# TensorE issue order of the two head sets in the chunked RWKV stage schedule

A Trainium2 kernel in raw Bass, reviewed for correctness before it was run.

## The reference

~~~python
import jax, jax.numpy as jnp
from jax import lax
import numpy as np
D_MODEL = 1024
BATCH = 1
SEQ = 128
DEPTH = 1
DEC_BATCH = 1
DEC_SEQ = 512
PAST_LEN = 256
GRID_W = 64
N_HEADS = 8
KV_HEADS = 2
Q_PER_KV = N_HEADS // KV_HEADS
HEAD_DIM = 64
ATTN_WIDTH = N_HEADS * HEAD_DIM
KV_WIDTH = KV_HEADS * HEAD_DIM
Q_BLOCK = 128
ROPE_THETA = 10000.0
ROPE_PAIRS = HEAD_DIM // 4
R_HEADS = 8
R_HEAD_DIM = 64
R_WIDTH = R_HEADS * R_HEAD_DIM
DECAY_RANK = 64
ICLR_RANK = 64
GATE_RANK = 128
R_IN_WIDTH = 3 * R_WIDTH + DECAY_RANK + ICLR_RANK + GATE_RANK
IN_WIDTH = ATTN_WIDTH + 2 * KV_WIDTH + R_IN_WIDTH + 2 * D_MODEL
D_FF = 2816
N_MOD = 6
NORM_EPS = 1e-6
GN_EPS = 64e-5
DECAY_OFFSET = 0.5
kernel_name = "hybrid_dit_attn_rwkv7_prefix_step"
def _rmsnorm(x, g):
    xf = x.astype(jnp.float32)
    y = xf * lax.rsqrt(jnp.mean(xf * xf, axis=-1, keepdims=True) + NORM_EPS)
    return (y * g.astype(jnp.float32)).astype(x.dtype)
def _modulate(h, shift, scale):
    return h * (1 + scale[:, None, :]) + shift[:, None, :]
def _dwconv3(x, w):
    xp = jnp.pad(x, ((0, 0), (1, 1), (0, 0)))
    return xp[:, :-2] * w[0] + xp[:, 1:-1] * w[1] + xp[:, 2:] * w[2]
def _axial_rope_tables(rows):
    row = jnp.repeat(jnp.arange(rows), GRID_W).astype(jnp.float32)
    col = jnp.tile(jnp.arange(GRID_W), rows).astype(jnp.float32)
    inv = 1.0 / (ROPE_THETA ** (jnp.arange(ROPE_PAIRS, dtype=jnp.float32) / ROPE_PAIRS))
    ang = jnp.concatenate([row[:, None] * inv, col[:, None] * inv], axis=-1)
    return jnp.cos(ang), jnp.sin(ang)
def _apply_rope(x, cos, sin):
    x1, x2 = jnp.split(x, 2, axis=-1)
    cos = cos.astype(x.dtype)
    sin = sin.astype(x.dtype)
    return jnp.concatenate([x1 * cos - x2 * sin, x2 * cos + x1 * sin], axis=-1)
def _block_attention(q, k, v):
    b, h, t, d = q.shape
    nb = t // Q_BLOCK
    qb = jnp.moveaxis(q.reshape(b, KV_HEADS, Q_PER_KV, nb, Q_BLOCK, d), 3, 0)
    scale = d ** -0.5
    def one_block(qblk):
        s = jnp.einsum("bkgqd,bkld->bkgql", qblk, k).astype(jnp.float32) * scale
        p = jax.nn.softmax(s, axis=-1).astype(v.dtype)
        return jnp.einsum("bkgql,bkld->bkgqd", p, v)
    o = lax.map(one_block, qb)
    o = jnp.moveaxis(o, 0, 3).reshape(b, h, t, d)
    return o.transpose(0, 2, 1, 3).reshape(b, t, h * d)
def _wkv7_scan(r, w, k, v, kk, a, s0, reverse):
    def step(s, inp):
        r_t, w_t, k_t, v_t, kk_t, a_t = inp
        sa = jnp.einsum("bhvk,bhk->bhv", s, -kk_t)
        s = (s * w_t[:, :, None, :] + sa[..., None] * (kk_t * a_t)[:, :, None, :]
             + v_t[..., None] * k_t[:, :, None, :])
        return s, jnp.einsum("bhvk,bhk->bhv", s, r_t)
    xs = tuple(jnp.moveaxis(z, 1, 0) for z in (r, w, k, v, kk, a))
    s_final, ys = lax.scan(step, s0, xs, reverse=reverse)
    return jnp.moveaxis(ys, 0, 1), s_final
def _rwkv7_bidir(u, p, s0):
    b, t, _ = u.shape
    f32 = jnp.float32
    u = _dwconv3(u, p["rwkv_conv"])
    splits = np.cumsum([R_WIDTH, R_WIDTH, R_WIDTH, DECAY_RANK, ICLR_RANK]).tolist()
    r, k, v, wd, ad, gd = jnp.split(u, splits, axis=-1)
    def heads(z):
        return z.reshape(b, t, R_HEADS, R_HEAD_DIM).astype(f32)
    rh, kh, vh = heads(r), heads(k), heads(v)
    kk = heads(k * p["rwkv_k_k"])
    kk = kk * lax.rsqrt(jnp.sum(kk * kk, axis=-1, keepdims=True) + 1e-12)
    ka = p["rwkv_k_a"].reshape(R_HEADS, R_HEAD_DIM).astype(f32)
    r_k = p["rwkv_r_k"].astype(f32)
    wd_t = jnp.tanh(wd)
    ys, bonus, finals = [], [], []
    for d, reverse in enumerate((False, True)):
        logw = -jax.nn.softplus(-(p["rwkv_w0"][d] + wd_t @ p["rwkv_w2"][d])) - DECAY_OFFSET
        w = jnp.exp(-jnp.exp(heads(logw)))
        a = jax.nn.sigmoid(heads(p["rwkv_a0"][d] + ad @ p["rwkv_a2"][d]))
        kd = kh * (1 + (a - 1) * ka)
        y, s_fin = _wkv7_scan(rh, w, kd, vh, kk, a, s0[:, d].astype(f32), reverse)
        ys.append(y)
        bonus.append(jnp.sum(rh * kd * r_k, axis=-1, keepdims=True) * vh)
        finals.append(s_fin)
    y = ys[0] + ys[1]
    mu = jnp.mean(y, axis=-1, keepdims=True)
    var = jnp.mean(jnp.square(y - mu), axis=-1, keepdims=True)
    y = ((y - mu) * lax.rsqrt(var + GN_EPS)).reshape(b, t, R_WIDTH)
    y = (y * p["rwkv_ln_g"].astype(f32) + p["rwkv_ln_b"].astype(f32)
         + (bonus[0] + bonus[1]).reshape(b, t, R_WIDTH))
    g = jax.nn.sigmoid(gd) @ p["rwkv_g2"]
    return y.astype(u.dtype) * g, jnp.stack(finals, axis=1)
def _layer(x, mod, p, rope, ctx_k, ctx_v, s0):
    b, t, _ = x.shape
    shift1, scale1, gate1, shift2, scale2, gate2 = jnp.split(mod, N_MOD, axis=-1)
    h = _modulate(_rmsnorm(x, p["norm1_g"]), shift1, scale1)
    proj = h @ p["w_in"]
    splits = np.cumsum([ATTN_WIDTH, KV_WIDTH, KV_WIDTH, R_IN_WIDTH, D_MODEL]).tolist()
    q, k, v, u, ga, gr = jnp.split(proj, splits, axis=-1)
    q = _rmsnorm(q.reshape(b, t, N_HEADS, HEAD_DIM), p["q_norm_g"]).transpose(0, 2, 1, 3)
    k = _rmsnorm(k.reshape(b, t, KV_HEADS, HEAD_DIM), p["k_norm_g"]).transpose(0, 2, 1, 3)
    v = v.reshape(b, t, KV_HEADS, HEAD_DIM).transpose(0, 2, 1, 3)
    if rope is None:
        keys, vals = k, v
    else:
        cos, sin = rope
        q = _apply_rope(q, cos, sin)
        keys = jnp.concatenate([_apply_rope(k, cos, sin), ctx_k.astype(k.dtype)], axis=2)
        vals = jnp.concatenate([v, ctx_v.astype(v.dtype)], axis=2)
    attn_o = _block_attention(q, keys, vals)
    rwkv_o, s_final = _rwkv7_bidir(u, p, s0)
    merged = (jax.nn.sigmoid(ga) * (attn_o @ p["w_attn_br"])
              + jax.nn.sigmoid(gr) * (rwkv_o @ p["w_rwkv_br"]))
    x = x + gate1[:, None, :] * (merged @ p["w_out"])
    h2 = _modulate(_rmsnorm(x, p["norm2_g"]), shift2, scale2)
    up = _dwconv3(h2 @ p["ffn_up"], p["ffn_conv"])
    up_u, up_g = jnp.split(up, 2, axis=-1)
    x = x + gate2[:, None, :] * ((jax.nn.silu(up_g) * up_u) @ p["ffn_down"])
    return x, k, v, s_final
def setup_inputs(seed: int = 0) -> dict:
    key = jax.random.key(seed)
    ks = jax.random.split(key, 40)
    nrm = jax.random.normal
    f32 = jnp.float32
    L = DEPTH
    conv_base = jnp.array([0.3, 1.0, 0.3], dtype=f32)[:, None]
    return {
        "x_prompt": nrm(ks[0], (BATCH, SEQ, D_MODEL), f32),
        "x_sample": nrm(ks[1], (DEC_BATCH, DEC_SEQ, D_MODEL), f32),
        "cache_k": nrm(ks[2], (DEC_BATCH, L, KV_HEADS, PAST_LEN, HEAD_DIM), f32),
        "cache_v": nrm(ks[3], (DEC_BATCH, L, KV_HEADS, PAST_LEN, HEAD_DIM), f32),
        "state_rwkv": 0.5 * nrm(ks[4], (DEC_BATCH, L, 2, R_HEADS, R_HEAD_DIM, R_HEAD_DIM), f32),
        "c": nrm(ks[5], (DEC_BATCH, D_MODEL), f32),
        "c_ctx": nrm(ks[6], (D_MODEL,), f32),
        "w_ada": 0.5 * D_MODEL ** -0.5 * nrm(ks[7], (L, D_MODEL, N_MOD * D_MODEL), f32),
        "b_ada": 0.02 * nrm(ks[8], (L, N_MOD * D_MODEL), f32),
        "norm1_g": 1.0 + 0.02 * nrm(ks[9], (L, D_MODEL), f32),
        "w_in": D_MODEL ** -0.5 * nrm(ks[10], (L, D_MODEL, IN_WIDTH), f32),
        "q_norm_g": 1.0 + 0.02 * nrm(ks[11], (L, HEAD_DIM), f32),
        "k_norm_g": 1.0 + 0.02 * nrm(ks[12], (L, HEAD_DIM), f32),
        "rwkv_conv": conv_base + 0.1 * nrm(ks[13], (L, 3, R_IN_WIDTH), f32),
        "rwkv_w0": 1.5 * nrm(ks[14], (L, 2, R_WIDTH), f32) - 1.5,
        "rwkv_w2": 0.5 * DECAY_RANK ** -0.5 * nrm(ks[15], (L, 2, DECAY_RANK, R_WIDTH), f32),
        "rwkv_a0": 0.5 * nrm(ks[16], (L, 2, R_WIDTH), f32),
        "rwkv_a2": 0.5 * ICLR_RANK ** -0.5 * nrm(ks[17], (L, 2, ICLR_RANK, R_WIDTH), f32),
        "rwkv_g2": GATE_RANK ** -0.5 * nrm(ks[18], (L, GATE_RANK, R_WIDTH), f32),
        "rwkv_k_k": 1.0 + 0.1 * nrm(ks[19], (L, R_WIDTH), f32),
        "rwkv_k_a": 1.0 + 0.1 * nrm(ks[20], (L, R_WIDTH), f32),
        "rwkv_r_k": 0.1 * nrm(ks[21], (L, R_HEADS, R_HEAD_DIM), f32),
        "rwkv_ln_g": 1.0 + 0.02 * nrm(ks[22], (L, R_WIDTH), f32),
        "rwkv_ln_b": 0.02 * nrm(ks[23], (L, R_WIDTH), f32),
        "w_attn_br": ATTN_WIDTH ** -0.5 * nrm(ks[24], (L, ATTN_WIDTH, D_MODEL), f32),
        "w_rwkv_br": R_WIDTH ** -0.5 * nrm(ks[25], (L, R_WIDTH, D_MODEL), f32),
        "w_out": D_MODEL ** -0.5 * nrm(ks[26], (L, D_MODEL, D_MODEL), f32),
        "norm2_g": 1.0 + 0.02 * nrm(ks[27], (L, D_MODEL), f32),
        "ffn_up": D_MODEL ** -0.5 * nrm(ks[28], (L, D_MODEL, 2 * D_FF), f32),
        "ffn_conv": conv_base + 0.1 * nrm(ks[29], (L, 3, 2 * D_FF), f32),
        "ffn_down": D_FF ** -0.5 * nrm(ks[30], (L, D_FF, D_MODEL), f32),
        "final_norm_g": 1.0 + 0.02 * nrm(ks[31], (D_MODEL,), f32),
    }
def reference(x_prompt, x_sample, cache_k, cache_v, state_rwkv, c, c_ctx,
              w_ada, b_ada, norm1_g, w_in, q_norm_g, k_norm_g, rwkv_conv,
              rwkv_w0, rwkv_w2, rwkv_a0, rwkv_a2, rwkv_g2, rwkv_k_k, rwkv_k_a,
              rwkv_r_k, rwkv_ln_g, rwkv_ln_b, w_attn_br, w_rwkv_br, w_out,
              norm2_g, ffn_up, ffn_conv, ffn_down, final_norm_g):
    rows = x_sample.shape[1] // GRID_W
    rope = _axial_rope_tables(rows)
    s_zero = jnp.zeros((x_prompt.shape[0], 2, R_HEADS, R_HEAD_DIM, R_HEAD_DIM), jnp.float32)
    xp, xs = x_prompt, x_sample
    new_k, new_v, new_s = [], [], []
    for l in range(DEPTH):
        p = {
            "norm1_g": norm1_g[l], "w_in": w_in[l], "q_norm_g": q_norm_g[l],
            "k_norm_g": k_norm_g[l], "rwkv_conv": rwkv_conv[l], "rwkv_w0": rwkv_w0[l],
            "rwkv_w2": rwkv_w2[l], "rwkv_a0": rwkv_a0[l], "rwkv_a2": rwkv_a2[l],
            "rwkv_g2": rwkv_g2[l], "rwkv_k_k": rwkv_k_k[l], "rwkv_k_a": rwkv_k_a[l],
            "rwkv_r_k": rwkv_r_k[l], "rwkv_ln_g": rwkv_ln_g[l], "rwkv_ln_b": rwkv_ln_b[l],
            "w_attn_br": w_attn_br[l], "w_rwkv_br": w_rwkv_br[l], "w_out": w_out[l],
            "norm2_g": norm2_g[l], "ffn_up": ffn_up[l], "ffn_conv": ffn_conv[l],
            "ffn_down": ffn_down[l],
        }
        mod_ctx = (jax.nn.silu(c_ctx) @ w_ada[l] + b_ada[l])[None, :]
        mod_lat = jax.nn.silu(c) @ w_ada[l] + b_ada[l]
        xp, k_ctx, v_ctx, s_ctx = _layer(xp, mod_ctx, p, None, None, None, s_zero)
        new_k.append(k_ctx)
        new_v.append(v_ctx)
        new_s.append(s_ctx)
        xs, _, _, _ = _layer(xs, mod_lat, p, rope, cache_k[:, l], cache_v[:, l], state_rwkv[:, l])
    y_prompt = _rmsnorm(xp, final_norm_g)
    y_sample = _rmsnorm(xs, final_norm_g)
    new_cache_k = jnp.stack(new_k, axis=1)
    new_cache_v = jnp.stack(new_v, axis=1)
    new_state_rwkv = jnp.stack(new_s, axis=1)
    return (y_prompt, y_sample, new_cache_k, new_cache_v, new_state_rwkv)
_drawn_inputs = setup_inputs
def setup_inputs(seed=0):
    import zlib
    import numpy as np
    out = dict(_drawn_inputs(seed))
    spreads = {}
    factors = {'cache_k': 8.0,
     'cache_v': 8.0,
     'state_rwkv': 8.0,
     'q_norm_g': 8.0,
     'k_norm_g': 9.377,
     'rwkv_ln_g': 24.825,
     'rwkv_ln_b': 22.585,
     'norm2_g': 7.935,
     'final_norm_g': 8.353}
    for name, (base, spread) in spreads.items():
        noise = np.random.default_rng([zlib.crc32(name.encode()), seed]).standard_normal(out[name].shape)
        drawn = base * np.exp(spread * noise) if base else spread * noise
        out[name] = __import__('jax').numpy.asarray(drawn.astype(out[name].dtype))
    for name, factor in factors.items():
        out[name] = (out[name] * factor).astype(out[name].dtype)
    return out
~~~

## The kernel before

This version passed the check below.

Parts that the change does not touch are left out, as marked.

~~~python
from contextlib import ExitStack
import numpy as np
import concourse.bass as bass
from concourse import mybir
ALU = mybir.AluOpType
ACT = mybir.ActivationFunctionType
F32 = mybir.dt.float32
F32R = mybir.dt.float32r
I32 = mybir.dt.int32
AX = mybir.AxisListType.X
ds = bass.ds
P = 128
D = 1024
KD = D // P
T = 640
LAT, CTX = 512, 128
TP = 644
L0, C0 = 1, 514
HALF = TP // 2
FLAT = 512 - HALF
NT = T // P
NU = 14
FF = 22
NBLK_U, NBLK_Q, NBLK_G = 7, 3, 8
BLK_BR = NBLK_U + NBLK_Q + NBLK_G
BLK_OUT = BLK_BR + 4
BLK_UP = BLK_OUT + 4
NBLK = BLK_UP + FF
WEL = KD * 256
LEVELS = (2, 4, 8, 16)
CH = 64
QK = 2 * 2 * 768 + 2 * 4 * LAT
QA = QK + 2 * P + 7 * 2 * 192
NC = T // CH
NG = 5
EHALF = float(np.exp(-0.5)) / 2
UNITS = (4, 0, 1, 2, 3)
EPS, GN_EPS = 1e-6, 64e-5
ADA_EARLY = 4
# ... lines 40 to 55 left out
def constants():
# ... lines 57 to 88 left out
    col = np.tile(np.arange(64), LAT // 64).astype(f32)
# ... lines 90 to 112 left out
def build(nc, io):
# ... lines 114 to 119 left out
    u_s = nc.dram_tensor("u_scratch", [12, P, T], F32, kind="Internal").ap()
    gate_s = nc.dram_tensor("gate_scratch", [KD, P, 2, TP], F32, kind="Internal").ap()
    qa_s = nc.dram_tensor("attention_scratch", [P, QA], F32, kind="Internal").ap()
    qc_s = nc.dram_tensor("context_q_scratch", [P, 4, CTX], F32, kind="Internal").ap()
    br_s = nc.dram_tensor("branch_scratch", [2, P, TP], F32, kind="Internal").ap()
# ... lines 125 to 134 left out
    def sem(name):
        return ctx.enter_context(nc.semaphore(name))
    ps = ctx.enter_context(nc.psum_tensor("ps", [P, 8, 512], F32))
# ... lines 138 to 157 left out
    common = ring_at = spot[0]
    whi, wlo = zip(*[[sb(f"{name}{s}", [P, WEL], F32R) for name in ("whi", "wlo")] for s in range(2)])
    ring_half = ring_at + 8 * WEL
    after_ring = spot[0]
# ... lines 162 to 188 left out
    def attention_inputs(at, name):
        spot[0] = at
        qa = sb(f"attention_inputs{name}", [P, QA])
        edges = [0, 3072, 5120, 7168, 7424, QA]
        k, q0, q1, kc, v = (qa[:, a:b] for a, b in zip(edges, edges[1:]))
        kst = k.bitcast(F32R).rearrange("p (a g n) -> p a g n", a=2, g=2)
        qst = [q.bitcast(F32R).rearrange("p (j n) -> p j n", j=4) for q in (q0, q1)]
# ... lines 196 to 246 left out
    ESIZE = NC * (CH + 1)
# ... lines 248 to 326 left out
    def cc(name, n=P):
        return con[:, CC[name]:CC[name] + n]
    ident, sel, blk1, rotm = cc("ident"), cc("sel", 2), cc("blk"), cc("rot")
    i64 = cc("i64", CH)
    mar = cc("mar", 4 * CH).rearrange("p (d n) -> p d n", d=2)
    near = cc("near", 2 * CH).bitcast(I32).rearrange("p (d n) -> p d n", d=2)
    lev = cc("lev", len(LEVELS) * 2 * CH).bitcast(I32).rearrange("p (l d n) -> p l d n", l=len(LEVELS), d=2)
    last = cc("last", 2 * CH).bitcast(I32).rearrange("p (d n) -> p d n", d=2)
    reset, cosT, sinT = cc("reset", T), cc("cos", LAT), cc("sin", LAT)
    def pc(name, i=0, n=1):
        return par[:, ds(PC[name] + i, n)]
    def halves(ap, n=TP):
        return ap[:, 0:HALF], ap[:, HALF:n]
    def out_halves(b, n=TP):
        at = b * 512 + FLAT
        return psf[:, at:at + HALF], psf[:, at + HALF:at + n]
    def tile(b, n=TP):
        return psf[:, b * 512 + FLAT:b * 512 + FLAT + n]
    def by_chunk(ap):
        return ap.rearrange("p (t n) -> p t n", t=NC)
    def steps_of(ap, n=2):
        return ap.rearrange("p (d q n) -> p d q n", d=2, q=n)
    par_ld, con_ld, sel_ld, x_ld = sem("par_loaded"), sem("constants_loaded"), sem("selection_loaded"), sem("x_loaded")
    ada_ld = [sem(f"ada_loaded{s}") for s in range(ADA_EARLY)]
    w_ld = [sem(f"weights_loaded{s}") for s in range(2)]
    hi_done, lo_done = sem("weights_hi_split"), sem("weights_lo_split")
    tile_done, tile_evac = sem("product_tile_done"), sem("product_tile_read")
    conv_done = sem("convolved")
    sq_done, sqa_done, sq_used, rs_done = sem("squares_ready"), sem("squares_added"), sem("squares_summed"), sem("rsqrt_ready")
    hh_done = sem("modulated_hi")
    xr_done, hf_done, h_done = sem("normalized"), sem("modulated"), sem("modulated_split")
    ctanh_done, silu_done = sem("silu_tanh"), sem("silu_ready")
    ada_done, row_done, modt_done = sem("mod_row_product"), sem("mod_row_copied"), sem("mod_turned")
    mod_done, setup_done = sem("mod_ready"), sem("derived_ready")
    dve, act, pool = sem("vector_steps"), sem("scalar_steps"), sem("pool_steps")
    barrier = sem("phase_over")
    u_st = [sem(f"u_stored{s}") for s in range(2)]
    g_st = [sem(f"gates_stored{s}") for s in range(2)]
    kv_st = sem("new_kv_stored")
    cache_ld, qa_st, qa_ld = sem("cache_loaded"), [sem(f"attention_inputs_stored{s}") for s in range(2)], sem("attention_inputs_loaded")
    asq_done, ass_done, arn_done, aqn_done, arot_done, arot_used, aq_done = (
        sem("q_squares"), sem("q_square_sums"), sem("q_rsqrt"), sem("q_normed"), sem("q_rotated"), sem("q_rotated_read"),
        sem("q_roped"))
    vt_done, vt_copied, ones_set = sem("v_turned"), sem("v_copied"), sem("ones_beside_v")
    qst_done, row_s_done, max_done, diag_done = sem("qk_parts"), sem("row_scores"), sem("score_max"), sem("max_on_diagonal")
    rexp_done, lnd_done, lse_done, lse_turned, lse_rows, q2_ld = (
        sem("row_exponentials"), sem("denominator_logs"), sem("lse_columns_set"), sem("lse_turned"), sem("lse_rows_set"),
        sem("q_again_loaded"))
    q2_zero, c_rows_done = sem("zeros_below_q"), sem("context_row_scores")
    st_done, exp_done, pv_done, rden_done, o_copied = (
        sem("key_scores"), sem("exponentials"), sem("values_added"), sem("denominators_inverted"), sem("heads_out_copied"))
    rw_ld = [[sem(f"rwkv_loaded{it}_{s}") for s in range(2)] for it in range(2)]
    low_done = sem("decay_gate_inputs")
    prep_read = sem("prep_products_read")
    pe_prep, ac_prep, dv_prep = sem("prep_products"), sem("prep_scalar"), sem("prep_vector")
    pe_g = [sem(f"chunk_products{s}") for s in range(2)]
    dv_g = [sem(f"chunk_vector{s}") for s in range(2)]
    ac_g = [sem(f"chunk_scalar{s}") for s in range(2)]
    po_g = [sem(f"chunk_levels{s}") for s in range(2)]
    sl_done = sem("first_states")
    pe_vt, vt_turned = [sem(f"values_turned{s}") for s in range(2)], [sem(f"values_copied{s}") for s in range(2)]
    pe_e = [sem(f"epilogue_products{s}") for s in range(2)]
    dv_e = [sem(f"epilogue_vector{s}") for s in range(2)]
    ac_e = [sem(f"epilogue_scalar{s}") for s in range(2)]
    ln_done, ex_done = sem("variance_log"), [sem(f"decays_ready{s}") for s in range(2)]
    rwo_done, kf_done, b_made = sem("rwkv_out"), sem("key_factor"), sem("kk_times_rate")
    rw_st = [sem(f"rwkv_stored{s}") for s in range(2)]
    ns_st = [sem(f"state_stored{s}") for s in range(2)]
    b_ld = [sem(f"rwkv_again_loaded{s}") for s in range(2)]
    pads_set, half_hi = sem("branch_pads_zero"), sem("half_of_branch_weights_hi")
    gl_ld = [sem(f"gates_loaded{s}") for s in range(2)]
    b_hi, b_lo = sem("branch_hi"), sem("branch_lo")
    mf_done, m_hi, m_lo = sem("merged"), sem("merged_hi"), sem("merged_lo")
    x1_ld = sem("x_again_loaded")
    tg_done, act_done = sem("gate_tanh"), sem("ffn_activated")
    wd_ld = [sem(f"down_loaded{s}") for s in range(2)]
    d_hi, d_lo, d_used, d_evac = sem("down_hi"), sem("down_lo"), sem("down_used"), sem("down_read")
    ysq_done, yacc_done, ysum_done = sem("y_squares"), sem("y_squares_added"), sem("y_squares_summed")
    yo_done, y_st = sem("y_ready"), [sem(f"y_stored{s}") for s in range(2)]
    block = ctx.enter_context(nc.Block())
    def phase_over(eng, n):
        eng.drain().then_inc(barrier, 1)
        eng.wait_ge(barrier, 4 * n)
    LAGGED = ("P0", "U0", "S0", "Y0", "P1", "U1", "S1", "Y1")
    PE_ST = ["KB", "P0", "U0", "S0", "H1", "Y0", "G1", "H2", "P1", "G2", "U1", "H3", "S1", "G3", "H4", "Y1", "G4", "H5", "TR",
             "G5", "KA"]
    DV_ST = ["AB", "R0", "T0", "S0", "C1", "C2", "S1", "C3", "Y1", "C4", "V5", "AK"]
    AC_ST = ["P0", "U0", "H1", "H2", "P1", "U1", "H3", "H4", "Y1", "H5", "TR"]
    PO_ST = ["R0"]
    ADDED = (0, 3, 4)
    def in_order(names):
        for r in range(NG + 1):
            for name in names:
                g = r - (name in LAGGED)
                none = name == "S1" and g == NG - 1 or name == "Y1" and (
                    names is DV_ST and g not in ADDED or names is AC_ST and g in ADDED[1:])
                if 0 <= g < NG and not none:
                    yield g, name
    def paired(names):
        return [(g, name, s) for g, name in in_order(names) for s in range(2)]
    COUNT = {}
    for names in (PE_ST, DV_ST, AC_ST, PO_ST):
        COUNT[id(names)] = {stage: n + 1 for n, stage in enumerate(in_order(names))}
    def at_stage(names, it, g, name):
        count = COUNT[id(names)]
        return it * len(count) + count[g, name]
    def tile_of(g, d):
        return NT - 1 if g == 0 else g - 1 if d == 0 else NG - 1 - g
    def chunk_of(g, d, q):
        return 2 * tile_of(g, d) + (q if d == 0 else 1 - q)
    def head_ticks(z):
        return range(4 + 26 * z // 12, 4 + 26 * (z + 1) // 12)
    def row_buffer(n):
        at = 1024 * ((n + 1) % 3)
        return psf[:, at:at + 768]
    def place_of(g, d):
        return d if tile_of(g, 0) <= tile_of(g, 1) else 1 - d
    def columns_of(s, first, second, n=1):
        return ex[s][:, first:second + 1:second - first].unsqueeze(2).broadcast_to([P, 2, CH])
    @block.sync
    def _(sp):
        sp.dma_start(par[:, :], par_d).then_inc(par_ld, 16)
        turn = CC["blk"]
        sp.dma_start(con[:, 0:turn], con_d[:, 0:turn]).then_inc(sel_ld, 16)
        sp.dma_start(xT[:, :, :], x_d).then_inc(x_ld, 16)
        for n in range(ADA_EARLY):
            sp.dma_start(adaw[n][:, :, :], wada_d[n]).then_inc(ada_ld[n], 16)
        for s in range(2):
            sp.dma_start(raw[s][:, :], wblk_d[s]).then_inc(w_ld[s], 16)
        sp.dma_start(con[:, turn:], con_d[:, turn:]).then_inc(con_ld, 16)
        with sp.Fori(1, BLK_BR // 2) as i:
            for s in range(2):
                sp.wait_ge(hi_done, 2 * i + s - 1)
                sp.wait_ge(lo_done, 2 * i + s - 1)
                sp.dma_start(raw[s][:, :], wblk_d[2 * i + s]).then_inc(w_ld[s], 16)
        sp.wait_ge(tile_done, 2 * BLK_BR)
        sp.wait_ge(qa_st[0], 16)
        sp.wait_ge(qa_st[1], 32)
        sp.dma_start(qa_used[:, :], qa_s).then_inc(qa_ld, 16)
        sp.dma_start(qc[:, :, :], qc_s).then_inc(qa_ld, 16)
        for p in range(2):
            sp.dma_start(q2f[p][0:64], qa_s[0:64, 3072 + 2048 * p:5120 + 2048 * p].rearrange("p (j n) -> p j n", j=4))\
                .then_inc(q2_ld, 16)
        u_of = u_s.rearrange("(j h) p n -> h p j n", j=3)
        for it in range(2):
            for s in range(2):
                sp.wait_ge(dv_g[s], at_stage(DV_ST, it, 0, "S1"))
                sp.dma_start(ns_d[2 * it + s], stf[s][:, :, :]).then_inc(ns_st[s], 16)
            if it == 0:
                for s in range(2):
                    sp.wait_ge(rwo_done, s + 1)
                    sp.dma_start(br_s[s], rwo[s][:, :]).then_inc(rw_st[s], 16)
                    sp.dma_start(hpw[s][:, :], hpw_d[2 + s]).then_inc(rw_ld[1][s], 16)
                    sp.dma_start(uc[s][:, :, :], u_of[2 + s]).then_inc(rw_ld[1][s], 16)
                sp.wait_ge(barrier, 12)
                sp.dma_start(raw[1][:, :], wblk_d[BLK_BR + 1]).then_inc(w_ld[1], 16)
                sp.wait_ge(b_lo, 4)
                sp.dma_start(raw[0][:, :], wblk_d[BLK_BR]).then_inc(w_ld[0], 16)
        def next_raw(b):
            sp.wait_ge(hi_done, b - 1)
            sp.wait_ge(lo_done, b - 1)
            sp.dma_start(raw[b % 2][:, :], wblk_d[b]).then_inc(w_ld[b % 2], 16)
        def next_ada(n):
            if n == 5:
                sp.wait_ge(b_lo, 8)
                sp.wait_ge(tile_done, 2 * BLK_OUT)
            elif n > 5:
                sp.wait_ge(ada_done, n - 1)
            sp.dma_start(adl[n % 2][:, :, :], wada_d[n]).then_inc(ada_ld[n % 2], 16)
        sp.wait_ge(rwo_done, 4)
        next_ada(4)
        for b in range(BLK_BR + 2, BLK_OUT + 2):
            next_raw(b)
        next_ada(5)
        next_ada(6)
        next_ada(7)
        for n in range(8, 12):
            next_raw(BLK_OUT + n - 6)
            next_ada(n)
        with sp.Fori(BLK_UP // 2 + 1, NBLK // 2) as i:
            for s in range(2):
                sp.wait_ge(hi_done, 2 * i + s - 1)
                sp.wait_ge(lo_done, 2 * i + s - 1)
                sp.dma_start(raw[s][:, :], wblk_d[2 * i + s]).then_inc(w_ld[s], 16)
        for s in range(2):
            sp.wait_ge(hi_done, NBLK - 1 + s)
            sp.wait_ge(lo_done, NBLK - 1 + s)
            sp.dma_start(raw[s][:, 0:512], wdn_d[s]).then_inc(wd_ld[s], 16)
        with sp.Fori(1, FF) as i:
            for s in range(2):
                sp.wait_ge(d_hi, 2 * i + s - 1)
                sp.wait_ge(d_lo, 2 * i + s - 1)
                sp.dma_start(raw[s][:, 0:512], wdn_d[2 * i + s]).then_inc(wd_ld[s], 16)
        for k in range(KD):
            sp.wait_ge(yo_done, k + 1)
            sp.dma_start(y_d[k], yout[k][:, :]).then_inc(y_st[k % 2], 16)
        for s in range(2):
            sp.wait_ge(y_st[s], 16 * KD // 2)
            sp.wait_ge(ns_st[s], 32)
    @block.gpsimd
    def _(gp):
# ... lines 528 to 555 left out
        def presets(it, groups=range(NG)):
            for g, name, s in paired(PO_ST):
                if g not in groups:
                    continue
                if g >= 2:
                    gp.wait_ge(pe_g[s], at_stage(PE_ST, it, g - 2, "U1"))
                gp.tensor_copy(rm[s][g % 2][:, :, :, :].rearrange("p d q n -> p (d q) n"),
                               i64.unsqueeze(1).broadcast_to([P, 4, CH])).then_inc(po_g[s], 1)
# ... lines 564 to 589 left out
        gp.wait_ge(b_lo, 4)
        gp.wait_ge(pe_g[0], at_stage(PE_ST, 1, NG - 1, "Y1"))
        for f in range(KD):
            if f >= 2:
# ... lines 594 to 600 left out
    def _(pe):
        def dense_tile(s, j, ks, xh, xl, outs, width, stop=True):
            for n, k in enumerate(ks):
                hi = whi[s][:, k * width + j * P:k * width + j * P + P]
                lo = wlo[s][:, k * width + j * P:k * width + j * P + P]
                first, last = n == 0, n == len(ks) - 1
                for w, x in ((hi, xl[n]), (lo, xh[n]), (hi, xh[n])):
                    for o, v in zip(outs, halves(x)):
                        mm = pe.matmul(o, w, v, start=first, stop=last and w is hi and x is xh[n])
                    first = False
            return mm
        def dense_block(b, s, xh, xl, then=None):
# ... lines 613 to 620 left out
        def dense_first(b, rows, xh, xl):
            pe.wait_ge(lo_done, b + 1)
            pe.wait_ge(hi_done, b + 1)
            for k in range(KD):
                pe.wait_ge(h_done, rows + k + 1)
                for j in range(2):
                    hi = whi[b % 2][:, k * 256 + j * P:k * 256 + j * P + P]
                    lo = wlo[b % 2][:, k * 256 + j * P:k * 256 + j * P + P]
                    for q, (w, x) in enumerate(((hi, xl[k]), (lo, xh[k]), (hi, xh[k]))):
                        for o, v in zip(out_halves(2 * j), halves(x)):
                            mm = pe.matmul(o, w, v, start=k == 0 and q == 0, stop=k == KD - 1 and q == 2)
                    if k == KD - 1:
# ... lines 633 to 640 left out
        def ada_late(n):
            ada_block(n + 1, 0, adl[n % 2], (ada_ld[n % 2], 16 * ((n - 4) // 2) + 32), 4)
        def square_sum(x, outs, first, last):
            for o, v in zip(outs, halves(x)):
                mm = pe.matmul(o, onesr[:, :].bitcast(F32), v, start=first, stop=last)
            return mm
        def x1_squares(k):
# ... lines 648 to 695 left out
        def chunk_stage(it, g, name, s):
# ... lines 697 to 706 left out
            def state(n):
                return smid[s] if g == 0 else si[s][(2 * g - 2 + n) % 2]
            first = g == 0 and q == 0
            if name in ("KB", "KA"):
                if name == "KA":
# ... lines 712 to 730 left out
                        for n, src in enumerate((bt[s], kt[s])):
                            for r in half:
                                mm = pe.matmul(bank(b2, CH, CH * (4 * d + 2 * q + n))[r], src[r, d, tokens(d, q)], ident[r, r],
                                               start=True, stop=True)
            elif name[0] == "H":
                l = int(name[1])
                dv("T0" if l == 1 else f"C{l - 1}")
                for turn in range(2):
                    for q in range(2):
                        for d in range(2):
                            for r, away in zip(half, half[::-1]):
                                left, right = (tm[s][r, d, q, :], ident[r, r]) if turn else \
                                    (abm[s][g % 2][r, d, q, 0, :], tm[s][r, d, q, :])
                                mm = pe.matmul(bank(b0 + d, CH, CH * (2 * turn + q))[away if d else r], left, right,
                                               start=True, stop=True)
            elif name[0] == "G":
                l = int(name[1])
                ac(f"H{l}")
                for q in range(2):
                    for d in range(2):
                        for r, away in zip(half, half[::-1]):
                            at = away if d else r
                            if l == 5:
                                mm = pe.matmul(bank(b0, CH, 4 * CH + CH * (2 * d + q))[at], hr[s][at, d, 0, q, :],
                                               rm[s][g % 2][at, d, q, :], start=True, stop=True)
                            else:
                                mm = pe.matmul(bank(b0 + d, CH, 4 * CH + CH * q)[r], hr[s][at, d, 1, q, :],
                                               hr[s][at, d, 0, q, :], start=True, stop=True)
            elif name[0] == "P":
                if q == 0:
                    ac("TR")
                    dv("AK")
                    if g > 0:
                        if g - 1 in ADDED:
                            dv("Y1", g - 1)
                        else:
                            ac("Y1", g - 1)
                    if g == 1:
                        pe.wait_ge(sl_done, it + 1)
                    elif g > 1:
                        dv("S1", g - 1)
                else:
                    dv("S0")
                    if g == NG - 1:
                        pe.wait_ge(pe_g[s], at_stage(PE_ST, it, g, "Y0"))
                for n in range(1 if first else 2):
                    for d in range(2):
                        for r, away in zip(half, half[::-1]):
                            left, right = (ar[s][r, d, chunk_of(g, d, q), 0, :], state(q)[r, d, :]) if n else \
                                (akm[s][g % 2][r, d, q, 0, :], vt64[s][r, chunk_of(g, d, q), :])
                            mm = pe.matmul(bank(b2 + d, CH, 6 * CH)[away if d else r], left, right, start=n == 0,
                                           stop=first or n == 1)
            elif name[0] == "U":
                ac(f"P{q}")
                if q == 0:
                    dv("V5")
                for d in range(2):
                    for r, away in zip(half, half[::-1]):
                        at = away if d else r
                        mm = pe.matmul(bank(b2 + d, CH, 7 * CH)[r], rm[s][g % 2][at, d, q, :], pw[s][at, d, :], start=True,
                                       stop=True)
            elif name[0] == "S":
                ac(f"U{q}")
                for d in range(2):
                    out = bank(b2, CH, 2 * P + CH * d)
                    if not first:
                        for r in half:
                            pe.matmul(out[r], ident[r, r], state(q)[r, d, :], start=True, stop=False)
                    for r in half:
                        pe.matmul(out[r], bkt[s][g % 2][r, d, q, 1, :], vt64[s][r, chunk_of(g, d, q), :], start=first, stop=False)
                    for r in half:
                        mm = pe.matmul(out[r], bkt[s][g % 2][r, d, q, 0, :], uw[s][r, d, :], start=False, stop=True)
            else:
                ac(f"U{q}")
                for d in range(2):
                    c = chunk_of(g, d, q)
                    out = bank(b3, CH, P * place_of(g, d) + CH * (c % 2))
                    for r in half:
                        pe.matmul(out[r], vt64[s][r, c, :], akm[s][g % 2][r, d, q, 1, :], start=True, stop=False)
                    for r in half:
                        mm = pe.matmul(out[r], uw[s][r, d, :], abm[s][g % 2][r, d, q, 1, :], start=False, stop=first)
                    if not first:
                        for r in half:
                            mm = pe.matmul(out[r], state(q)[r, d, :], ar[s][r, d, c, 1, :], start=False, stop=True)
            mm.then_inc(pe_g[s], 1)
        def ac_turned(it, s):
            pe.wait_ge(vt_turned[s], it + 1)
        def turn_values(it, s):
            for c in range(NC):
                for h in range(2):
                    r = slice(64 * h, 64 * h + 64)
                    mm = pe.matmul(bank(4 * s + 2 if it else 4 + 2 * s, CH, CH * c)[r], uc[s][r, 2, CH * c:CH * c + CH], ident[r, r], start=True,
                                   stop=True)
            mm.then_inc(pe_vt[s], 1)
        def chunks(it):
            for s in range(2):
                if it:
                    turn_values(it, s)
                else:
                    pe.wait_ge(vt_turned[s], 1)
            for g, name, s in paired(PE_ST):
                if it == 0 and g == 0 and s == 0 and name in ("KB", "TR"):
                    pe.wait_ge(tile_evac, 2 * BLK_BR + (1 if name == "KB" else 2))
                chunk_stage(it, g, name, s)
            for j in range(4):
                for s in range(2):
                    if j == 0:
                        pe.wait_ge(dv_g[s], at_stage(DV_ST, it, NG - 1, "Y1"))
                        b, w, x = 0, blk1, ep[s][0]
                    elif j == 1:
                        pe.wait_ge(ac_e[s], 2 * it + 1)
                        b, w, x = 2, blk1, ep[s][2][:, :]
                    elif j == 2:
                        pe.wait_ge(dv_e[s], 3 * it + 2)
                        b, w, x = 0, blk1, ep[s][3][:, :]
                    else:
                        pe.wait_ge(ln_done, 2 * it + s + 1)
                        b, w, x = 2, gcur[s][:, :], gdT[:, :]
                    at = (4 * s + b) * 512
                    pe.matmul(psf[:, at:at + 512], w, x[:, 0:512], start=True, stop=True)
                    pe.matmul(psf[:, at + 512:at + T], w, x[:, 512:T], start=True, stop=True).then_inc(pe_e[s], 1)
            if it == 0:
                for s in range(2):
                    pe.wait_ge(rwo_done, s + 1)
        for b in range(1, NBLK_Q):
            dense_block(b, b % 2, hhi, hlo)
        for b in range(NBLK_Q, NBLK_Q + NBLK_U):
            dense_block(b, b % 2, hhi, hlo, lambda j: between_u_tiles(2 * (b - NBLK_Q) + j))
        def prepare_product(it, n):
            tb = tbs[it]
            pe.wait_ge(prep_read, 10 * it + n + 1 + it)
            if n < 2:
                pe.wait_ge(ac_prep, 8 * it + n + 1)
                w, x = blk1, tb[8 * n][:, :]
            else:
                s = (n - 2) // 4
                pe.wait_ge(rw_ld[it][s], 32)
                pe.wait_ge(low_done, 1)
                d, low = (n - 2) % 4 // 2, n % 2
                rows = slice(64 * low, 64 * low + 64)
                w, x = wcur[s][rows, d, :], wdad[rows, :]
            at = 3072 if it else 2048 + 1024 * (n % 2)
            pe.matmul(psf[:, at:at + 512], w, x[:, 0:512], start=True, stop=True)
            pe.matmul(psf[:, at + 512:at + T], w, x[:, 512:T], start=True, stop=True).then_inc(pe_prep, 1)
        def between_gates(t):
            if t == 14:
                pe.wait_ge(prep_read, 12)
                for s in range(2):
                    turn_values(0, s)
            if t == 3:
                for s in range(2):
                    prepare_product(0, s)
            elif t % 2 == 0 and 4 <= t < 12:
                for j in range(2):
                    prepare_product(0, t - 2 + j)
        for b in range(NBLK_Q + NBLK_U, BLK_BR):
            dense_block(b, b % 2, hhi, hlo, lambda j: between_gates(2 * (b - NBLK_Q - NBLK_U) + j))
        chunks(0)
        phase_over(pe, 2)
        pe.wait_ge(qa_ld, 32)
        def between_heads(i):
            e, k = (i - 4) // 6, (i - 4) % 6
            if 2 <= i < 4:
                prepare_product(1, i - 2)
            elif 0 <= e < 4 and k in (0, 2):
                if i == 4:
                    pe.wait_ge(lse_rows, 4)
                prepare_product(1, 2 + 2 * e + k // 2)
        def row_scores(n):
            u, h, qt = n // 8, n // 4, n % 4
            if n >= 3:
                pe.wait_ge(rexp_done, n - 2)
            q = qst_u[h % 2][:, u, qt * P:qt * P + P]
            for keys in (slice(0, 512), slice(512, 768)):
                out = row_buffer(n)[:, keys]
                pe.matmul(out, q, kst_u[:, 0, u // 2, keys], start=True, stop=False)
                mm = pe.matmul(out, q2[h % 2][:, u, qt * P:qt * P + P], kst_u[:, 1, u // 2, keys], start=False, stop=True)
            mm.then_inc(row_s_done, 1)
        def lse_turn(half, b):
            pe.wait_ge(lse_done, half + 1)
            for qt in range(4):
                mm = pe.matmul(bank(b, P, P * qt)[64:128], lse_cols[:, qt, :], ident, start=True, stop=True)
            mm.then_inc(lse_turned, 1)
        def context_rows():
            for j in range(4):
                for p in range(2):
                    rows = slice(64 * p, 64 * p + 64)
                    mm = pe.matmul(bank(6 + p, P, P * j), qc[rows, j, :], k2c_u[rows, j // 2, :], start=True, stop=True)
            mm.then_inc(c_rows_done, 1)
        def key_scores(u, c):
            for p in range(2):
                m = 12 * u + 2 * c + p
                if m < 4:
                    pe.wait_ge(rexp_done, 30 if m < 2 else 31)
                else:
                    pe.wait_ge(exp_done, m - 1)
                if c == 0:
                    pe.wait_ge(lse_rows, 2 * u + p + 1)
                out = bank(m % 4)
                pe.matmul(out, kst_u[:, 0, u // 2, c * P:c * P + P], qst_u[p][:, u, :], start=True, stop=False)
                pe.matmul(out, kst_u[:, 1, u // 2, c * P:c * P + P], q2[p][:, u, :], start=False, stop=True)\
# ... lines 932 to 1015 left out
        def out_first():
# ... lines 1017 to 1019 left out
            for k in range(KD):
# ... lines 1021 to 1025 left out
                for q, (w, x) in enumerate(((hi, mlo[k]), (lo, mhi[k]), (hi, mhi[k]))):
                    for o, v in zip(out_halves(0), halves(x)):
                        mm = pe.matmul(o, w, v, start=k == 0 and q == 0, stop=k == KD - 1 and q == 2)
            mm.then_inc(tile_done, 1)
# ... lines 1030 to 1058 left out
        def down_unit(n, s, k, again=False):
            second = k == 1 and n == 1
            pe.wait_ge(d_hi, n + 1)
            pe.wait_ge(d_lo, n + 1)
            xh, xl = (dhi_second, dlo_second) if second else (dhi[s], dlo[s])
            for f in (2, 3, 0, 1) if k == 0 and not again else range(4):
                at = (4 + f if second else f) * P
                hi, lo = (w[0 if second else s][:, at:at + P] for w in (whi, wlo))
                outs = out_halves(2 * f, TP - 2)
                if again:
# ... lines 1069 to 1071 left out
                for q, (w, x) in enumerate(((hi, xl), (lo, xh), (hi, xh))):
                    for o, v in zip(outs, halves(x, TP - 2)):
                        mm = pe.matmul(o, w, v, start=(k == 0 and q == 0), stop=(k == FF - 1 and q == 2))
            mm.then_inc(d_used, 1)
# ... lines 1076 to 1091 left out
    def _(ac):
# ... lines 1093 to 1285 left out
        def chunks(it):
            if it:
                values_turned(1)
            for g, name, s in paired(AC_ST):
                b0, b1, b2, b3 = range(4 * s, 4 * s + 4)
                ac.wait_ge(pe_g[s], at_stage(PE_ST, it, g, name))
                if name[0] == "H":
                    if name == "H5":
# ... lines 1294 to 1412 left out
        next_hi(BLK_UP + 1, 1)
        def up_block(b, j0, s, first, split):
            for j in range(2):
                conv_evac(2 * b + j, j, pc("fconv", 6 * j0 + 3 * j + 1), fraw, facc, None if first else 2 * j0 + NU + j - 1)
            if split:
                next_hi(b + 2, s)
# ... lines 1419 to 1422 left out
        with ac.Fori(1, FF // 2 - 1) as i:
            for s in range(2):
                up_block(2 * i + s + BLK_UP, 2 * i + s, s, False, True)
        def down_hi(n, s, k, first):
            ac.wait_ge(wd_ld[s], 8 * (n - s) + 16)
            if not first:
                ac.wait_ge(d_used, n - 1)
            second = first and s == 1
            ac.activation(whi[0][:, 512:1024] if second else whi[s][:, 0:512], raw[s][:, 0:512], ACT.Copy)
            ac.activation((dhi_second if second else dhi[s])[:, :], af[:, k, :], ACT.Copy).then_inc(d_hi, 1)
        up_block(NBLK - 2, FF - 2, 0, False, False)
        ac.wait_ge(act_done, 2)
# ... lines 1435 to 1455 left out
    def _(dv):
        st = Steps(dv, dve)
        TT, STT, TS = dv.tensor_tensor, dv.scalar_tensor_tensor, dv.tensor_scalar
# ... lines 1459 to 1626 left out
        def chunk_stage(it, g, name, s):
# ... lines 1628 to 1632 left out
            def product(n):
                dv.wait_ge(pe_g[s], at_stage(PE_ST, it, g, n))
            if name in ("AB", "AK"):
                b, dst = (b0, abm[s]) if name == "AB" else (b1, akm[s])
# ... lines 1637 to 1728 left out
        def chunks(it):
            first_states(it)
            for g, name, s in paired(DV_ST):
                chunk_stage(it, g, name, s)
                if it and s:
                    between_stages(g, name)
            epilogue(it)
            if it:
                for k in (6, 7):
                    lows(k)
        first = prepare(0)
        for t in range(2 * NBLK_G):
            b = NBLK_Q + NBLK_U + t // 2
# ... lines 1742 to 1746 left out
            if 4 <= t < 12:
                for part in range((3 if t % 4 == 2 else 4) if t % 2 == 0 else 2):
                    next(first)
        chunks(0)
        phase_over(dv, 2)
        second = prepare(1)
        dv.memset(lse_cols[:, :, :], 0.0)
        def score_max(n):
# ... lines 1755 to 1778 left out
        def between_heads(i):
            if i == 5:
                next(second)
            if 7 <= i < 30 and (i - 7) % 6 < 5:
                next(second)
            if i == 17:
                next(second)
        def context_diagonals():
            dv.wait_ge(c_rows_done, 1)
# ... lines 1788 to 1882 left out
        with dv.Fori(1, FF // 2 - 1) as i:
# ... lines 1884 to 1886 left out
            st.leave(FF // 2 - 2)
        def down_lo(n, s, k, second=False):
            dv.wait_ge(d_hi, n + 1)
            wh, wl = (w[0][:, 512:1024] if second else w[s][:, 0:512] for w in (whi, wlo))
            xh, xl = (dhi_second, dlo_second) if second else (dhi[s], dlo[s])
            TT(wl, raw[s][:, 0:512], wh.bitcast(F32), ALU.subtract)
            TT(xl[:, :], af[:, k, :], xh[:, :].bitcast(F32), ALU.subtract).then_inc(d_lo, 1)
        up_block(NBLK - 2, FF - 2, 0, False)
        down_lo(0, 0, 0)
        down_lo(1, 1, 1, second=True)
        up_block(NBLK - 1, FF - 1, 1, False)
        for g in range(2):
# ... lines 1899 to 1960 left out
OUTS = (("y", (KD, P, TP)), ("nk", (P, CTX)), ("nv", (P, CTX)), ("ns", (4, P, 2, 64)))
def program(nc, arrays):
    io = {k: nc.dram_tensor(f"in_{k}", a.shape, F32, kind="ExternalInput").ap() for k, a in arrays.items()}
    io["outs"] = [nc.dram_tensor(f"out_{k}", s, F32, kind="ExternalOutput").ap() for k, s in OUTS]
# ... lines 1965 to 1979 left out
~~~

## The change

The chunk phase runs two independent sets of heads through the same list of TensorE stages, and until now it issued each stage for set 0 and then at once for set 1. The change lets set 0 run one stage further ahead, so that TensorE alternates a stage of set 0 with the preceding stage of set 1. While one set waits for its VectorE or ScalarE evacuation, the other set has products to issue. VectorE, ScalarE and GpSimd keep their paired order, and the first stage of both sets still goes out before set 0's second.

~~~diff
--- before.py
+++ after.py
@@ -423,8 +423,16 @@
                 if 0 <= g < NG and not none:
                     yield g, name
     def paired(names):
         return [(g, name, s) for g, name in in_order(names) for s in range(2)]
+    def staggered(names):
+        stages = list(in_order(names))
+        first = [(g, name, 0) for g, name in stages]
+        second = [(g, name, 1) for g, name in stages]
+        out = [first[0], second[0], first[1]]
+        for a, b in zip(first[2:], second[1:]):
+            out += [a, b]
+        return out + [second[-1]]
     COUNT = {}
     for names in (PE_ST, DV_ST, AC_ST, PO_ST):
         COUNT[id(names)] = {stage: n + 1 for n, stage in enumerate(in_order(names))}
     def at_stage(names, it, g, name):
@@ -827,9 +835,9 @@
                 if it:
                     turn_values(it, s)
                 else:
                     pe.wait_ge(vt_turned[s], 1)
-            for g, name, s in paired(PE_ST):
+            for g, name, s in staggered(PE_ST):
                 if it == 0 and g == 0 and s == 0 and name in ("KB", "TR"):
                     pe.wait_ge(tile_evac, 2 * BLK_BR + (1 if name == "KB" else 2))
                 chunk_stage(it, g, name, s)
             for j in range(4):
~~~

## The check

The check is the build for the chip, then a run in the instruction-level simulator with its race detector on. The run must end, and the outputs must be finite and agree with the reference within bounds. The ways it can end:

A. it passes
B. a data race: two accesses to the same memory (SBUF, PSUM or DRAM) that nothing orders, a PSUM bank conflict among them
C. a semaphore race: a wait that different increments can meet, or an increment or clear that is not ordered with a wait and can change what the wait sees
D. deadlock or hang: instructions wait on each other for ever, whether the build finds the cycle, the simulator stops, or the run times out
E. NaN or inf turns up in an output or on the way
F. wrong values: finite, but they differ from the reference by more than the check allows
G. a read of memory that was never written or still holds another tile's data, or an access out of bounds
H. the build refuses the kernel: no space, an operand or instruction that the hardware rules do not allow, or a check of the builder such as low-precision accumulation
I. the chip stops the program with an error

## The review, before the run

**The new order.** Call set 0's stages A0..An-1 and set 1's B0..Bn-1. `staggered` gives A0, B0, A1, A2, B1, A3, B2, ..., An-1, Bn-2, Bn-1. That is 3 + 2(n-2) + 1 = 2n entries, each stage once, in unchanged order within a set. `pe_g[s]` is per set and `COUNT` comes from `in_order`, so every `at_stage` number still names the same instruction.

**Deadlock, the first risk.** A(k+1) now goes out before B(k), while the other engines still run set 0 then set 1 per stage. A cycle needs A(k+1) to wait on a set-0 stage that follows, in its engine's queue, a set-1 stage needing B(k) or later.

Full-round PE indices are KB 0, P0 1, U0 2, S0 3, H1 4, Y0 5, G1 6, H2 7, P1 8, G2 9, U1 10, H3 11, S1 12, G3 13, H4 14, Y1 15, G4 16, H5 17, TR 18, G5 19, KA 20.
- ScalarE consumes 1, 2, 4, 7, 8, 10, 11, 14, 15, 17, 18, strictly rising.
- VectorE, reading the hidden waits from the stage names, consumes AB 0, S0 3, C1 6, C2 9, S1 12, C3 13, Y1 15, C4 16, V5 19, AK 20.

Tight cases:
- H4 (A14) needs C3 of set 0, behind S1 of set 1, which needs B12. B12 is issued just before A14.
- H5 (A17) needs C4, behind Y1 of set 1, which needs B15. It is issued.
- S0 (A3) needs ScalarE U0, behind P0 of set 1, which needs B1. It is issued.
- The next KB follows B19, so a wait on V5 or AK is still satisfiable.
- Only AB, R0 and T0 share index 0. In round 0, H1 is A1 and T0 of set 0 sits behind AB of set 1, which needs B0. The opening `[first[0], second[0], first[1]]` issues B0 first.

The last round (P0 U0 S0 Y0 P1 U1 Y1) passes the same test. GpSimd presets wait on `U1` of g-2, a round earlier.

**PSUM.** Set s owns banks 4s..4s+3, so reuse is within a set, and its waits (`dv("S0")`, `ac(f"P{q}")`, `ac(f"U{q}")`, `dv(f"C{l-1}")`) are unchanged.

The PSUM page of the Trainium skill says that writes from different row tiles of one tiling mode into one bank and quadrant at the same time collide. In b3, P and U for d=1 write `away`, while Y writes `r`.
- U to Y is ordered by `ac(f"U{q}")`.
- Y0 to P1 is ordered because H2 waits on C1, which follows G1 and Y0 of the same set. In the last round the explicit `pe_g[s]` wait on Y0 does it.
- Y1 to the next P0 has the `Y1` waits.

None of these depends on the other set.

**First use of banks 0–3.** The `tile_evac` guards sit on set 0's KB and TR. TR is still the first use of bank 2 in iteration 0. Set 1's banks are covered by `vt_turned` and `prep_read` before the loop.

**SBUF operands.** `rm`, `pw`, `uw`, `hr`, `tm`, `abm`, `akm`, `bkt`, `si`, `ar` and `vt64` are all indexed by s. Constants are only read.

**Least trusted place.** `gp.wait_ge(pe_g[0], at_stage(PE_ST, 1, NG - 1, "Y1"))`. In paired order that count also implied that U1 of set 1 had finished; now it implies only P1 of set 1. The lost reads are `rm[1][0]` and `pw[1]`. A race needs the buffers filled after this wait to overlay exactly those. Anything Y1 of set 1 reads was already unprotected by this wait, so a safe old layout probably lies in set 0's memory. The allocation is not shown. Hidden `between_stages` waits are the other unknown, but they follow set-1 stages, whose `pe_g[1]` counts now imply more of set 0.

**Epilogue, numerics, shapes.** The epilogue starts after the last B stage and waits on each set's final Y1. Same operands, same accumulation order per bank and no new allocation, so values do not change.

A 85%, B 5%, C 1%, D 6%, E 0.5%, F 1%, G 0.5%, H 0.5%, I 0.5%.

Forecast: A.

## The result

The version passed the check. It also gave the right result on a Trainium2 chip.

## An earlier try

An earlier version of this change deadlocked:

~~~text
DeadlockException: Deadlock detected!
simulate(): machine quiescent with 70 timeline(s) still parked — deadlock:
  core 0 I-10225: parked on SemWait { wait: SyncWait { sync_type: semaphore, id: 179, ant_name: Some("chunk_products0"), wait_mode: sem_ge_imm, wait_value: Some(2), wait_reg: None }, receive_overhead_ns: 8 }
  core 0 I-10227: parked on DeviceAcquire { device: Engine { engine: Activation, component: WAIT_STAGE }, role: OTHER, parts: DeviceParts { mask: 65535, mode: 0 } }
  core 0 I-10229: parked on DeviceAcquire { device: Engine { engine: Activation, component: WAIT_STAGE }, role: OTHER, parts: DeviceParts { mask: 65535, mode: 0 } }
  core 0 I-10231: parked on DeviceAcquire { device: Engine { engine: Activation, component: WAIT_STAGE }, role: OTHER, parts: DeviceParts { mask: 65535, mode: 0 } }
  core 0 I-10233: parked on DeviceAcquire { device: Engine { engine: Activation, component: WAIT_STAGE }, role: OTHER, parts: DeviceParts { mask: 65535, mode: 0 } }
  core 0 I-10235: parked on DeviceAcquire { device: Engine { engine: Activation, component: WAIT_STAGE }, role: OTHER, parts: DeviceParts { mask: 65535, mode: 0 } }
[cut]
~~~

From that version to this one:

~~~diff
--- before.py
+++ after.py
@@ -422,20 +422,20 @@
                     names is DV_ST and g not in ADDED or names is AC_ST and g in ADDED[1:])
                 if 0 <= g < NG and not none:
                     yield g, name
     def paired(names):
         return [(g, name, s) for g, name in in_order(names) for s in range(2)]
     def staggered(names):
         stages = list(in_order(names))
         first = [(g, name, 0) for g, name in stages]
         second = [(g, name, 1) for g, name in stages]
-        out = [first[0]]
-        for a, b in zip(first[1:], second):
+        out = [first[0], second[0], first[1]]
+        for a, b in zip(first[2:], second[1:]):
             out += [a, b]
         return out + [second[-1]]
     COUNT = {}
     for names in (PE_ST, DV_ST, AC_ST, PO_ST):
         COUNT[id(names)] = {stage: n + 1 for n, stage in enumerate(in_order(names))}
     def at_stage(names, it, g, name):
         count = COUNT[id(names)]
         return it * len(count) + count[g, name]
     def tile_of(g, d):
~~~

## Which parts matter

Each of these was run through the same check:

- the change without its part at lines 831 to 831 (from `for g, name, s in paired(PE_ST):`) of the kernel before: passed the check

## Why

The change alters one thing: the order in which TensorE issues the stages of the two head sets in `chunks`. The other engines keep `paired`.

**Counts.** `PE_ST` has 21 names over five groups, less `S1` of the last group, so 104 stages per set. `staggered` yields 3 + 2·102 + 1 = 208 entries, each stage once and in unchanged order within a set. `mm.then_inc(pe_g[s], 1)` is per set and `COUNT` comes from `in_order`, so every `at_stage` value still names the same stage.

**The opening, where the earlier try failed.** In the first round the lagged names drop out, so the list opens `KB`, `H1`, `G1`. The earlier list issued `KB` of set 0, then `H1` of set 0, then `KB` of set 1.

After `first_states`, VectorE's stage order opens `AB` set 0, `AB` set 1, `R0` set 0, `R0` set 1, `T0` set 0. `H1` of set 0 waits by `dv("T0" if l == 1 else f"C{l - 1}")`. `T0` of set 0 stands behind `AB` of set 1. `AB` of set 1 needs `KB` of set 1; that wait is in left-out lines, so this step is inferred. In the earlier order `KB` of set 1 came after `H1` of set 0 on TensorE, which closes the cycle.

The tool message fits: the instruction parked on `chunk_products0` has `wait_value: Some(2)`. In iteration 0 `KB` counts 1 and `H1` counts 2, and `H1` is ScalarE's first stage. So `H1` of set 0 never completed.

The accepted version opens `[first[0], second[0], first[1]]`, which puts `KB` of set 1 ahead of `H1` of set 0. The issue orders of the two versions differ in nothing else, and that swap turns the deadlock into a pass.

**Why the rest needs no such care.** Later, stage k+1 of set 0 goes out with set 1 issued through stage k−1. A cycle needs a step that consumes set 1's stage k or later to stand ahead of what set 0 waits for. With the TensorE waits that are visible, and VectorE's left-out waits inferred from the stage names, the tight cases close. `H4` waits on `C3`, which stands behind `S1` of set 1, already issued. `H5` waits on `C4`, which stands behind `Y1` of set 1, already issued. In later rounds `P0`, `U0` and `S0` stand between `KB` and `H1`, so the opening's problem does not come back.

**PSUM and SBUF.** Banks go by `range(4 * s, 4 * s + 4)` and the working buffers by `[s]`, so reuse is ordered within one set by waits that did not change. An order that let `P1` write bank b3 before `Y0` was done there could collide. The wait of `H2` on `C1`, which is inferred to follow `G1` and so `Y0`, and in the last round the explicit wait on `Y0`, prevent that.

**A weakened implication.** `gp.wait_ge(pe_g[0], at_stage(PE_ST, 1, NG - 1, "Y1"))` once also implied that `U1` of set 1 was done; now it implies only `P1`. The race detector reported nothing. Which buffers follow that wait is not shown, so the reason it is safe is not settled.

**What the runs leave open.** The run without the part at line 831 leaves `staggered` unused and restores the old order. It passed, which shows only that the new order is not needed for correctness. A stagger of two stages, and any gain in time, are not run.

## On a chip

The version also gave the right result on a Trainium2 chip, so the outputs of that run are not in doubt. That run does not show every relative timing of the engines; the Trainium skill's "PSUM — Partial Sum Buffer" says that clashing accesses to one bank and quadrant raise an error or give wrong data, and here the code's per-set banks and waits, as far as they are shown, keep them apart.

## The review in hindsight

The forecast of A was right. The step that decided it was the look at the first round: "In round 0, H1 is A1 and T0 of set 0 sits behind AB of set 1, which needs B0." It then tied safety to `[first[0], second[0], first[1]]`. The earlier try, which lacked exactly that opening, deadlocked with ScalarE parked on the count of `H1` of set 0, as this reasoning predicts.

The review also stated the general form of the cycle before testing cases, so the tight places were tested against queue order and not merely against each set's own waits. The place it trusted least, the GpSimd wait on `Y1` of set 0, did lose an implied ordering, but the check found no race there. One slip does not change the result: for d=1 `U` writes `[r]` from operands at `away`, where the review says that it writes `away`; the row tiles still cross. Other steps rested on left-out lines, and most were marked so.

## What to carry to other kernels

When one engine's issue order is changed and the others keep theirs, take each wait of the moved work, find what it waits for in the other engine's queue, and check that everything ahead of it there can finish with what has already been issued. Do this separately for the first and last rounds: here stages that are normally far apart became neighbours in round 0, and a one-stage lead that worked elsewhere deadlocked there. Also list the waits that relied on the old order to imply progress of the other stream.
